# A change to a kernel

A Trainium2 kernel in Tile. Each change is traced through the code before it is run; then its result is given, and at the end why.

## The inputs

From the reference program:

~~~python
D_MODEL = 1024
BATCH = 1
SEQ = 512
DEPTH = 1
CHUNK = 64
EPS = 1e-6
LRU_WIDTH = D_MODEL
LRU_HEADS = 8
LRU_HEAD_DIM = LRU_WIDTH // LRU_HEADS
LRU_CONV = 4
LRU_C = 8.0
CONV_WIDTH = D_MODEL
CONV_GROUPS = 8
CONV_K = 3
N_BRANCHES = 2
IN_COLS = 2 * LRU_WIDTH + 3 * CONV_WIDTH + N_BRANCHES * D_MODEL
PEER_HEADS = 8
PEER_NKEYS = 128
PEER_N = PEER_NKEYS * PEER_NKEYS
PEER_DKEY = 256
PEER_HALF = PEER_DKEY // 2
PEER_TOPK = 16
PEER_BLOCK = 128
kernel_name = "hybrid_rglru_shortconv_peer"
_drawn_inputs = setup_inputs
def setup_inputs(seed: int = 0) -> dict:
    key = jax.random.key(seed)
    ks = jax.random.split(key, 20)
    f = jnp.float32
    L = DEPTH
    def nrm(k, shape, scale):
        return jax.random.normal(k, shape, f) * scale
    x = nrm(ks[0], (BATCH, SEQ, D_MODEL), 1.0)
    norm1_g = 1.0 + nrm(ks[1], (L, D_MODEL), 0.02)
    w_in = nrm(ks[2], (L, D_MODEL, IN_COLS), D_MODEL ** -0.5)
    conv_a_w = nrm(ks[3], (L, LRU_CONV, LRU_WIDTH), LRU_CONV ** -0.5)
    conv_a_b = nrm(ks[4], (L, LRU_WIDTH), 0.01)
    w_a = nrm(ks[5], (L, LRU_HEADS, LRU_HEAD_DIM, LRU_HEAD_DIM), LRU_HEAD_DIM ** -0.5)
    b_a = nrm(ks[6], (L, LRU_WIDTH), 0.01)
    w_x = nrm(ks[7], (L, LRU_HEADS, LRU_HEAD_DIM, LRU_HEAD_DIM), LRU_HEAD_DIM ** -0.5)
    b_x = nrm(ks[8], (L, LRU_WIDTH), 0.01)
    a_init = jax.random.uniform(ks[9], (L, LRU_WIDTH), f, 0.9, 0.999)
    sig = a_init ** (1.0 / LRU_C)
    lru_lambda = jnp.log(sig) - jnp.log1p(-sig)
    conv_b_w = nrm(ks[10], (L, CONV_K, CONV_WIDTH), CONV_K ** -0.5)
    w_out = nrm(ks[11], (L, D_MODEL, D_MODEL), D_MODEL ** -0.5)
    norm2_g = 1.0 + nrm(ks[12], (L, D_MODEL), 0.02)
    peer_wq = nrm(ks[13], (L, D_MODEL, PEER_HEADS * PEER_DKEY), D_MODEL ** -0.5)
    peer_subkeys = nrm(ks[14], (L, PEER_HEADS, 2, PEER_NKEYS, PEER_HALF), PEER_HALF ** -0.5)
    peer_u = nrm(ks[15], (L, PEER_N, D_MODEL), D_MODEL ** -0.5)
    peer_v = nrm(ks[16], (L, PEER_N, D_MODEL), PEER_HEADS ** -0.5)
    final_g = 1.0 + nrm(ks[17], (D_MODEL,), 0.02)
    return {"x": x, "norm1_g": norm1_g, "w_in": w_in, "conv_a_w": conv_a_w, "conv_a_b": conv_a_b,
            "w_a": w_a, "b_a": b_a, "w_x": w_x, "b_x": b_x, "lru_lambda": lru_lambda,
            "conv_b_w": conv_b_w, "w_out": w_out, "norm2_g": norm2_g, "peer_wq": peer_wq,
            "peer_subkeys": peer_subkeys, "peer_u": peer_u, "peer_v": peer_v, "final_g": final_g}
def setup_inputs(seed=0):
    import zlib
    import numpy as np
    out = dict(_drawn_inputs(seed))
    spreads = {}
    factors = {'b_a': 51.297, 'b_x': 38.198, 'final_g': 8.238}
    for name, (base, spread) in spreads.items():
        noise = np.random.default_rng([zlib.crc32(name.encode()), seed]).standard_normal(out[name].shape)
        drawn = base * np.exp(spread * noise) if base else spread * noise
        out[name] = __import__('jax').numpy.asarray(drawn.astype(out[name].dtype))
    for name, factor in factors.items():
        out[name] = (out[name] * factor).astype(out[name].dtype)
    return out
~~~

## The kernel

This version passes the check below.

~~~python
from contextlib import ExitStack, contextmanager
import concourse.bass as bass
import concourse.tile as tile
from concourse import mybir
from concourse.masks import make_identity
from concourse._compat import with_exitstack
F32 = mybir.dt.float32
F32R = mybir.dt.float32r
F16 = mybir.dt.float16
I32 = mybir.dt.int32
U32 = mybir.dt.uint32
AF = mybir.ActivationFunctionType
ALU = mybir.AluOpType
AX = mybir.AxisListType
P = 128
S = 512
D = 1024
KD = D // P
NTT = S // P
HEADS = 8
TOPK = 16
NKEY = 128
NDT = NTT - 1
TD = NDT * P
TG = TD - P
EPS = 1e-6
LRU_C = 8.0
GSC = 16384.0
NEG = -3.0e38
CROWS = [16 // (a + 1) for a in range(16)]
NC = sum(CROWS)
CGROUPS = [(0, 1, 16), (1, 1, 8), (2, 1, 5), (3, 1, 4), (4, 1, 3), (5, 3, 2), (8, 8, 1)]
OC = 8
AHEAD = 6
SPILL = 54
OB = 2
HST = (0,0,0)+(1,)*13+(1,2,2,2)
HB = (6, 6, 0)
HX = (14, 15, 16)
HPRE = 2
WARM = 0
PSEC = 0
WT0 = 2
WTN = 8
HPRO = 1
HPRO2 = 2
GSTEP = (1, 0, 0)
OPOOL = ()
SB = 3
RB = 6
DR = 3
GTAIL = 0.5
LATE = 2
GLEFT = 3
GR = 3
TWO = ("xa", "xc", "cv", "hh", "yb", "gga", "sma")
@with_exitstack
def tile_block(ctx: ExitStack, tc: tile.TileContext, x, w_in, vecs, w_ax, w_out, n2row, w_q, skT,
               uT, u_tab, v_tab, frow, out, dbg=None):
    nc = tc.nc
    sync, act, dve, pool, pe = nc.sync, nc.scalar, nc.vector, nc.gpsimd, nc.tensor
    const = ctx.enter_context(tc.tile_pool(name="const", bufs=1))
    strm = ctx.enter_context(tc.tile_pool(name="strm", bufs=1))
    ps = ctx.enter_context(tc.tile_pool(name="ps", bufs=1, space=bass.MemoryType.PSUM))
    dram = ctx.enter_context(tc.tile_pool(name="dram", bufs=1, space=bass.MemoryType.DRAM))
    def ps_a(name):
        return ps.tile([P, 512], F32, tag="a", name=name, bufs=2)
    def ps_b(name):
        return ps.tile([P, 512], F32, tag="b", name=name, bufs=6)
    ident = const.tile([P, P], F32, name="ident")
    make_identity(nc, ident)
    vec = const.tile([P, 13, KD], F32, name="vec")
    one = const.tile([P, 1], F32, name="one")
    dve.memset(one, 1.0)
    act.activation(one, one, AF.Sqrt)
    x2d = dram.tile([NTT, P, D], F32, name="x2d")
    @contextmanager
    def pinned():
        bb = nc.cur_bb.bb
        n0 = len(bb.instructions)
        yield
        last = {}
        for ins in bb.instructions[n0:]:
            e = ins.engine
            if e in last and e != mybir.EngineType.SP:
                tc.add_manual_dep(ins, last[e].name, mybir.DependencyInfo(
                    mybir.DependencyClass.NoSync, mybir.DependencyReason.DATA), reason="order")
            last[e] = ins
    def dump(name, ap):
        if dbg is not None and name in dbg:
            sync.dma_start(dbg[name], ap)
    def load(src, name, nsub=None):
        raw = strm.tile([P, D], F32, tag="raw", name=f"raw_{name}", bufs=RB)
        dst = raw if nsub is None else raw.rearrange("p (a b) -> p a b", a=nsub)
        sync.dma_start(dst, src)
        return raw
    def split(raw, name, lo_eng, pl=None):
        hi = (pl or strm).tile([P, D], F32R, tag="hi", name=f"hi_{name}", bufs=SB)
        lo = (pl or strm).tile([P, D], F32R, tag="lo", name=f"lo_{name}", bufs=SB)
        act.activation(hi, raw, AF.Copy)
        lo_eng.tensor_tensor(lo, raw, hi, op=ALU.subtract)
        return hi, lo
    def load_split(src, name, lo_eng, nsub=None):
        return split(load(src, name, nsub), name, lo_eng)
    def sumsq(src, dst, pl, name):
        junk = pl.tile([P, D], F32, tag="junk", name=f"nj_{name}", bufs=1)
        act.activation(junk[:, :src.shape[1]], src, AF.Square, accum_out=dst)
    def rstd_of(ss, pl, name):
        n = ss.shape[1]
        ms, y, w = [pl.tile([P, n], F32, tag=f"nst{n}{m}", name=f"nst{m}_{name}", bufs=2) for m in range(3)]
        dve.tensor_scalar(ms, ss, 1.0 / D, EPS, op0=ALU.mult, op1=ALU.add)
        act.activation(y, ms, AF.Sqrt)
        dve.reciprocal(y, y)
        dve.tensor_tensor(w, y, y, op=ALU.mult)
        dve.tensor_tensor(w, w, ms, op=ALU.mult)
        dve.tensor_scalar(w, w, -0.5, 1.5, op0=ALU.mult, op1=ALU.add)
        dve.tensor_tensor(y, y, w, op=ALU.mult)
        return y
    def turn(t, src, r, pts, pl, name):
        dg = pl.tile([P, P], F32, tag="dg", name=f"dg_{name}", bufs=NTT)
        dve.tensor_scalar(dg, ident, r, None, op0=ALU.mult)
        for k in range(KD):
            pe.matmul(pts[k][:, t * P:(t + 1) * P], src[:, k * P:(k + 1) * P], dg, start=True, stop=True)
    def turn_out(pts, g_row, hi, lo):
        for k in range(KD):
            g = vec[:, g_row, k:k + 1]
            act.activation(hi[:, k, :], pts[k], AF.Copy, scale=g)
            dve.scalar_tensor_tensor(lo[:, k, :], pts[k], g, hi[:, k, :], op0=ALU.mult, op1=ALU.subtract)
    def turn_ps(name):
        return [(ps_a if k < 2 else ps_b)(f"pt_{name}_{k}") for k in range(KD)]
    def mm3(pt, wh, wl, xh, xl, ks, start=True, stop=True):
        n = len(ks)
        for m, k in enumerate(ks):
            pe.matmul(pt, wh(k), xh(k), start=start and m == 0, stop=False)
            pe.matmul(pt, wh(k), xl(k), start=False, stop=False)
            pe.matmul(pt, wl(k), xh(k), start=False, stop=stop and m == n - 1)
    a1h = const.tile([P, KD, S], F32R, name="a1h")
    a1l = const.tile([P, KD, S], F32R, name="a1l")
    with ExitStack() as fctx:
        fp = fctx.enter_context(tc.tile_pool(name="fp", bufs=1))
        xs = []
        for t in range(NTT):
            xt = fp.tile([P, D], F32, name=f"x{t}")
            sync.dma_start(xt, x[t * P:(t + 1) * P, :])
            xs.append(xt)
        sync.dma_start(vec, vecs)
        sp = fp.tile([P, KD], F32, name="sp")
        def section(s, c):
            hi, lo = in0.pop() if in0 else load_split(w_in[s * KD + c], f"in{s}_{c}", pool if c * 7 + s < PSEC else dve)
            pt = ps_a(f"pin{s}_{c}") if s % 2 else ps_b(f"pin{s}_{c}")
            mm3(pt, lambda k: hi[:, k * P:(k + 1) * P], lambda k: lo[:, k * P:(k + 1) * P],
                lambda k: a1h[:, k, :], lambda k: a1l[:, k, :], range(KD))
            return pt
        ss1 = fp.tile([P, NTT], F32, name="ss1")
        pts = turn_ps("n1")
        with pinned():
            for n in range(WARM):
                pe.transpose(pts[n % 2][:, :P], ident, ident)
            for t in range(NTT):
                sumsq(xs[t], ss1[:, t:t + 1], fp, f"n1_{t}")
                turn(t, xs[t], rstd_of(ss1[:, t:t + 1], fp, f"n1_{t}"), pts, fp, f"n1_{t}")
            raw = load(w_in[0], "in0_0")
            in0 = [split(raw, "in0_0", dve)]
            turn_out(pts, 11, a1h, a1l)
            pin0 = section(0, 0)
            lam = vec[:, 7, :]
            ab = fp.tile([P, KD], F32, name="sp_ab")
            y = fp.tile([P, KD], F32, name="sp_y")
            z = fp.tile([P, KD], F32, name="sp_z")
            z2 = fp.tile([P, KD], F32, name="sp_z2")
            q = fp.tile([P, KD], F32, name="sp_q")
            act.activation(ab, lam, AF.Abs)
            act.activation(y, ab, AF.Exp, scale=-1.0)
            dve.tensor_scalar(z, y, 2.0, None, op0=ALU.add)
            dve.reciprocal(z, z)
            dve.tensor_tensor(z, z, y, op=ALU.mult)
            dve.tensor_tensor(z2, z, z, op=ALU.mult)
            dve.tensor_scalar(q, z2, 1.0 / 19, 1.0 / 17, op0=ALU.mult, op1=ALU.add)
            for m in (15, 13, 11, 9, 7, 5, 3, 1):
                dve.tensor_tensor(q, q, z2, op=ALU.mult)
                dve.tensor_scalar(q, q, 1.0 / m, None, op0=ALU.add)
            dve.tensor_tensor(q, q, z, op=ALU.mult)
            dve.tensor_scalar(ab, lam, -1.0, 0.0, op0=ALU.mult, op1=ALU.max)
            dve.scalar_tensor_tensor(sp, q, 2.0, ab, op0=ALU.mult, op1=ALU.add)
            dve.tensor_scalar(sp, sp, LRU_C / 2.0, None, op0=ALU.mult)
        ml = fp.tile([P, KD, S], F32R, name="ml")
        mh = fp.tile([P, KD, S], F32R, tag="mh", name="mh", bufs=1)
        def tmp(name, shape=None, dt=F32):
            tag = name.split("_")[0]
            return fp.tile(shape or [P, S], dt, tag=tag, name=name, bufs=2 if tag in TWO else 1)
        def v(row, c):
            return vec[:, row, c:c + 1]
        for c in range(KD):
            pxa = section(0, c) if c else pin0
            xa = tmp(f"xa_{c}", [P, S + 3])
            dve.memset(xa[:, 0:3], 0.0)
            act.activation(xa[:, 3:], pxa, AF.Copy)
            xc = tmp(f"xc_{c}")
            dve.tensor_scalar(xc, xa[:, 0:S], v(0, c), v(4, c), op0=ALU.mult, op1=ALU.add)
            for j in range(1, 4):
                dve.scalar_tensor_tensor(xc, xa[:, j:j + S], v(j, c), xc, op0=ALU.mult, op1=ALU.add)
            xch = tmp(f"xch_{c}", dt=F32R)
            xcl = tmp(f"xcl_{c}", dt=F32R)
            act.activation(xch, xc, AF.Copy)
            dve.tensor_tensor(xcl, xc, xch, op=ALU.subtract)
            wax = tmp(f"wax_{c}", [P, 2, P])
            sync.dma_start(wax, w_ax[c])
            waxh = tmp(f"waxh_{c}", [P, 2, P], F32R)
            waxl = tmp(f"waxl_{c}", [P, 2, P], F32R)
            act.activation(waxh, wax, AF.Copy)
            dve.tensor_tensor(waxl, wax, waxh, op=ALU.subtract)
            pga = section(1, c)
            gga = tmp(f"gga_{c}")
            act.activation(gga, pga, AF.Gelu_apprx_tanh)
            pcb = section(4, c)
            cbs = tmp(f"cbs_{c}")
            act.activation(cbs, pcb, AF.Copy)
            pgt = []
            for g in range(2):
                pt = ps_b(f"pgt{g}_{c}")
                mm3(pt, lambda k: waxh[:, g, :], lambda k: waxl[:, g, :],
                    lambda k: xch, lambda k: xcl, [0])
                pgt.append(pt)
            rg = tmp(f"rg_{c}")
            ig = tmp(f"ig_{c}")
            act.activation(rg, pgt[0], AF.Sigmoid, bias=v(5, c))
            act.activation(ig, pgt[1], AF.Sigmoid, bias=v(6, c))
            th = tmp(f"th_{c}")
            act.activation(th, rg, AF.Tanh, scale=sp[:, c:c + 1])
            sq = tmp(f"sq_{c}")
            act.activation(sq, th, AF.Sqrt)
            rc = tmp(f"rc_{c}")
            dve.tensor_scalar(rc, th, 1.0, None, op0=ALU.add)
            dve.reciprocal(rc, rc)
            aa = tmp(f"aa_{c}")
            dve.tensor_scalar(aa, th, -1.0, 1.0, op0=ALU.mult, op1=ALU.add)
            dve.tensor_tensor(aa, aa, rc, op=ALU.mult)
            dve.scalar_tensor_tensor(sq, sq, 2.0, rc, op0=ALU.mult, op1=ALU.mult)
            dve.tensor_tensor(ig, ig, xc, op=ALU.mult)
            dve.tensor_tensor(sq, sq, ig, op=ALU.mult)
            hh = tmp(f"hh_{c}")
            dve.tensor_tensor_scan(hh, aa, sq, initial=0.0, op0=ALU.mult, op1=ALU.add)
            dve.tensor_tensor(hh, hh, gga, op=ALU.mult)
            pvb = section(2, c)
            cv = tmp(f"cv_{c}", [P, S + 2])
            dve.memset(cv[:, 0:2], 0.0)
            dve.tensor_tensor(cv[:, 2:], pvb, cbs, op=ALU.mult)
            yb = tmp(f"yb_{c}")
            dve.tensor_scalar(yb, cv[:, 0:S], v(8, c), None, op0=ALU.mult)
            for j in range(1, 3):
                dve.scalar_tensor_tensor(yb, cv[:, j:j + S], v(8 + j, c), yb, op0=ALU.mult, op1=ALU.add)
            pbb = section(3, c)
            dve.tensor_tensor(yb, pbb, yb, op=ALU.mult)
            pma = section(5, c)
            sma = tmp(f"sma_{c}")
            act.activation(sma, pma, AF.Sigmoid)
            pmb = section(6, c)
            smb = tmp(f"smb_{c}")
            act.activation(smb, pmb, AF.Sigmoid)
            dve.tensor_tensor(hh, hh, sma, op=ALU.mult)
            dve.tensor_tensor(yb, yb, smb, op=ALU.mult)
            dve.tensor_tensor(hh, hh, yb, op=ALU.add)
            act.activation(mh[:, c, :], hh, AF.Copy)
            dve.tensor_tensor(ml[:, c, :], hh, mh[:, c, :], op=ALU.subtract)
        ss2 = fp.tile([P, 2, NTT], F32, name="ss2")
        t0 = const.tile([P, D], F32, name="t0")
        n2b = fp.tile([P, D], F32, name="n2b")
        sync.dma_start(n2b, n2row.partition_broadcast(P))
        def out_mm(pt, w, kp, t):
            hi, lo = w
            mm3(pt, lambda k: mh[:, k, t * P:(t + 1) * P], lambda k: ml[:, k, t * P:(t + 1) * P],
                lambda k: hi[:, (k % 2) * 512:(k % 2 + 1) * 512], lambda k: lo[:, (k % 2) * 512:(k % 2 + 1) * 512],
                [2 * kp, 2 * kp + 1], start=kp == 0, stop=kp == 3)
        def out_add(pt, h, t):
            sl = slice(h * 512, (h + 1) * 512)
            dve.tensor_tensor(xs[t][:, sl], pt, xs[t][:, sl], op=ALU.add)
            sumsq(xs[t][:, sl], ss2[:, h, t:t + 1], fp, f"n2_{h}_{t}")
        for h in range(2):
            pts = [ps_b(f"po{h}_{t}") for t in range(NTT)]
            held = []
            for kp in range(4):
                src = w_out[kp * 256:(kp + 1) * 256, h * 512:(h + 1) * 512].rearrange("(a p) d -> p a d", p=P)
                w = load_split(src, f"out{h}_{kp}", dve, nsub=2)
                if h == 1 and kp >= 2:
                    held.append((kp, w))
                    continue
                for t in range(NTT):
                    out_mm(pts[t], w, kp, t)
            for t in range(NTT):
                for kp, w in held:
                    out_mm(pts[t], w, kp, t)
                out_add(pts[t], h, t)
            if h == 0:
                act.activation(one, ss2[:, 0, 0:1], AF.Sqrt)
        pts = turn_ps("n2")
        for t in range(NTT):
            dve.tensor_tensor(ss2[:, 0, t:t + 1], ss2[:, 0, t:t + 1], ss2[:, 1, t:t + 1], op=ALU.add)
            r = rstd_of(ss2[:, 0, t:t + 1], fp, f"n2_{t}")
            turn(t, xs[t], r, pts, fp, f"n2_{t}")
            if t == 0:
                dve.scalar_tensor_tensor(t0, xs[0], r, n2b, op0=ALU.mult, op1=ALU.mult)
        turn_out(pts, 12, a1h, a1l)
        for t in range(NTT):
            act.dma_start(x2d[t], xs[t])
            dump(f"x2_{t}", xs[t])
    gp = ctx.enter_context(tc.tile_pool(name="gp", bufs=1))
    eall = gp.tile([P, NTT, P], F32, name="eall")
    gall = gp.tile([P, NTT, P], F32, name="gall")
    ei0 = gp.tile([P, P], I32, name="ei0")
    w0 = gp.tile([P, P], F32, name="w0")
    d0 = gp.tile([P, P], F32, name="d0")
    ha = ctx.enter_context(tc.tile_pool(name="ha", bufs=1))
    gidx = {}
    rpool = [(gp, GR)]
    gcnt = [0]
    def gather(tab, n, name):
        ix = gidx.get(name, ei0[:, n:n + 1])
        rp, nb = rpool[gcnt[0] % len(rpool)]
        gcnt[0] += 1
        rows = rp.tile([P, D], F32, tag="rows", name=name, bufs=nb)
        ins = pool.indirect_dma_start(out=rows, out_offset=None, in_=tab,
                                in_offset=bass.IndirectOffsetOnAxis(ap=ix, axis=0))
        tc.keep_in_program_order(ins)
        return rows
    dq = []
    def gather_u(n):
        rows = gather(u_tab, n, f"ru{n}")
        dq.append(lambda: dve.scalar_tensor_tensor(rows, rows, 1.0, t0, op0=ALU.mult, op1=ALU.mult,
                                                   accum_out=d0[:, n:n + 1]))
    def drain(left):
        while len(dq) > left:
            dq.pop(0)()
    def gather_w(h):
        hs = slice(h * TOPK, (h + 1) * TOPK)
        act.activation(w0[:, hs], d0[:, hs], AF.Gelu_apprx_tanh)
        dve.tensor_tensor(w0[:, hs], w0[:, hs], gall[:, 0, hs], op=ALU.mult)
    def gather_v(n):
        rows = gather(v_tab, n, f"rv{n}")
        dq.append(lambda: dve.scalar_tensor_tensor(acc0, rows, w0[:, n:n + 1], acc0, op0=ALU.mult, op1=ALU.add))
    hg = {}
    hn = 0
    def h_tile(i, lo_eng):
        hi, lo = load_split(uT[i], f"u{i}", lo_eng)
        h_act(i, h_mm(i, hi, lo))
    def h_mm(i, hi, lo):
        pt = ps_a(f"ph{i}")
        mm3(pt[:, :TD], lambda k: hi[:, k * P:(k + 1) * P], lambda k: lo[:, k * P:(k + 1) * P],
            lambda k: a1h[:, k, P:], lambda k: a1l[:, k, P:], range(KD))
        return pt
    def h_act(i, pt):
        g = ha.tile([P, TD], F32, tag="hg", name=f"hg{i}", bufs=AHEAD)
        act.activation(g, pt[:, :TD], AF.Gelu_apprx_tanh)
        if i >= NKEY - SPILL:
            act.dma_start(hd[i - (NKEY - SPILL)], g)
        else:
            hg[i] = g
    def h_get(i):
        if i not in hg:
            hg[i] = ha.tile([P, TD], F32, tag="hg", name=f"hr{i}", bufs=AHEAD)
            sync.dma_start(hg[i], hd[i - (NKEY - SPILL)])
        return hg[i]
    hd = dram.tile([max(SPILL, 1), P, TD], F32, name="hd")
    hord = list(range(NKEY - SPILL, NKEY)) + list(range(NKEY - SPILL))
    nlag = SPILL + AHEAD
    gd = dram.tile([P, P, TG], F32, name="gd")
    pend = []
    def flush():
        while pend:
            h_act(*pend.pop(0))
    def h_load():
        nonlocal hn
        if hn < nlag:
            raws.append((hord[hn], load(uT[hord[hn]], f"u{hord[hn]}")))
            hn += 1
    def h_split(pl=None):
        here = sum(1 for e in nxt if e[2] is None)
        if here < 3 - (pl is not None):
            pl = None
        elif pl is None or len(nxt) - here >= 3:
            return
        if raws:
            i, raw = raws.pop(0)
            nxt.append((i, split(raw, f"u{i}", pool, pl), pl))
    def h_run():
        if nxt:
            i, (hi, lo), _ = nxt.pop(0)
            pend.append((i, h_mm(i, hi, lo)))
    raws, nxt = [], []
    def h_turn(n):
        for _ in range(n):
            if len(raws) < 2:
                h_load()
            h_run()
            h_split()
            flush()
    order = pinned()
    order.__enter__()
    with ExitStack() as qctx:
        qp = qctx.enter_context(tc.tile_pool(name="qp", bufs=1))
        ic = qp.tile([P, NC, TOPK], F16, name="ic")
        pool.iota(ic, pattern=[[1, NC], [0, TOPK]], base=0, channel_multiplier=0, allow_small_or_imprecise_dtypes=True)
        def top16(items, w, nm):
            mrs = []
            for vals, idx, src in items:
                dve.max(vals[:, 0:8], src)
            for vals, idx, src in items:
                dve.max_index(idx[:, 0:8], vals[:, 0:8], src)
            for n, (vals, idx, src) in enumerate(items):
                mr = qp.tile([P, P], F32, tag="mr", name=f"mr_{nm}_{n}", bufs=NTT)
                dve.match_replace(out=mr[:, :w], in_to_replace=vals[:, 0:8], in_values=src, imm_value=NEG)
                mrs.append(mr)
            for mr, (vals, idx, src) in zip(mrs, items):
                dve.max(vals[:, 8:16], mr[:, :w])
            for mr, (vals, idx, src) in zip(mrs, items):
                dve.max_index(idx[:, 8:16], vals[:, 8:16], mr[:, :w])
        def cand(dst, a, b, eng):
            c0 = 0
            for (r0, nr, w) in CGROUPS:
                o = dst[:, :, c0:c0 + nr * w].rearrange("p t (r w) -> p t r w", r=nr)
                i0 = a[:, :, r0:r0 + nr].unsqueeze(3).to_broadcast([P, NTT, nr, w])
                i1 = b[:, :, 0:w].unsqueeze(2).to_broadcast([P, NTT, nr, w])
                eng.tensor_tensor(o, i0, i1, op=ALU.add)
                c0 += nr * w
        skh = qp.tile([P, 2 * HEADS, NKEY], F32R, name="skh")
        skl = qp.tile([P, 2 * HEADS, NKEY], F32R, name="skl")
        NM = 2 * HEADS
        qraw, qsp, pqs, qhl, pcs = {}, {}, {}, {}, {}
        hv = {}
        def q_load(m):
            if m < NM:
                qraw[m] = load(w_q[m], f"q{m}")
        def q_split(m):
            if m < NM:
                qsp[m] = split(qraw[m], f"q{m}", dve if m == 0 else pool, qp if m > 1 else None)
        def q_mm(m):
            hi, lo = qsp.pop(m)
            pqs[m] = ps_a(f"pq{m}")
            mm3(pqs[m], lambda k: hi[:, k * P:(k + 1) * P], lambda k: lo[:, k * P:(k + 1) * P],
                lambda k: a1h[:, k, :], lambda k: a1l[:, k, :], range(KD))
        def q_hl(m):
            qh = qp.tile([P, S], F32R, tag="qh", name=f"qh{m}", bufs=2)
            ql = qp.tile([P, S], F32R, tag="ql", name=f"ql{m}", bufs=2)
            act.activation(qh, pqs[m], AF.Copy)
            dve.tensor_tensor(ql, pqs[m], qh, op=ALU.subtract)
            qhl[m] = (qh, ql)
        def sc_mm(m):
            qh, ql = qhl.pop(m)
            psc = ps_b(f"psc{m}")
            mm3(psc, lambda k: skh[:, m, :], lambda k: skl[:, m, :], lambda k: qh, lambda k: ql, [0])
            scs = qp.tile([P, S], F32, tag="scs", name=f"scs{m}", bufs=2)
            act.activation(scs, psc, AF.Copy)
            pcs[m] = scs
        def sc_tr(m):
            scs = pcs[m]
            pcs[m] = ps_b(f"pc{m}")
            for t in range(NTT):
                pe.transpose(pcs[m][:, t * P:(t + 1) * P], scs[:, t * P:(t + 1) * P], ident)
        def sc_top(m):
            h, p2 = divmod(m, 2)
            if p2 == 0:
                hv[h] = dict(
                    st=qp.tile([P, 2, NTT, TOPK], F32, tag="st", name=f"st{h}", bufs=2),
                    si=qp.tile([P, 2, NTT, TOPK], U32, tag="si", name=f"si{h}", bufs=2))
            pc = pcs.pop(m)
            top16([(hv[h]["st"][:, p2, t, :], hv[h]["si"][:, p2, t, :], pc[:, t * P:(t + 1) * P])
                   for t in range(NTT)], P, f"s{m}")
        def head_cand(h):
            v_ = hv[h]
            st, si = v_["st"], v_["si"]
            sf = qp.tile([P, 2, NTT, TOPK], F32, tag="sf", name=f"sf{h}", bufs=2)
            dve.tensor_copy(sf, si)
            dve.tensor_scalar(sf[:, 0], sf[:, 0], float(NKEY), None, op0=ALU.mult)
            cv = qp.tile([P, NTT, NC], F32, tag="cv", name=f"cv{h}", bufs=2)
            ce = v_["ce"] = qp.tile([P, NTT, NC], F32, tag="ce", name=f"ce{h}", bufs=3)
            cand(cv, st[:, 0], st[:, 1], dve)
            cand(ce, sf[:, 0], sf[:, 1], pool)
            be = v_["be"] = qp.tile([P, NTT, TOPK], F32, tag="be", name=f"be{h}", bufs=3)
            po = qp.tile([P, NTT, TOPK], U32, tag="po", name=f"po{h}", bufs=2)
            pf = v_["pf"] = qp.tile([P, NTT, TOPK], F16, tag="pf", name=f"pf{h}", bufs=2)
            top16([(be[:, t, :], po[:, t, :], cv[:, t, :]) for t in range(NTT)], NC, f"c{h}")
            dve.tensor_copy(pf, po)
            dve.tensor_tensor(gall[:, :, h * TOPK:(h + 1) * TOPK], be, be[:, :, 0:1].to_broadcast([P, NTT, TOPK]),
                              op=ALU.subtract)
        def head_eq(h):
            v_ = hv[h]
            v_["ev"] = []
            for t in range(NTT):
                eq = qp.tile([P, NC, TOPK], F16, tag="eq", name=f"eq{h}_{t}", bufs=3)
                ev = qp.tile([P, NC, TOPK], F32, tag="ev", name=f"ev{h}_{t}", bufs=7)
                dve.tensor_tensor(eq, ic, v_["pf"][:, t, :].unsqueeze(1).to_broadcast([P, NC, TOPK]), op=ALU.is_equal)
                v_["ev"].append((eq, ev))
        def head_mul(h, ts, eng=None):
            for t in ts:
                eq, ev = hv[h]["ev"][t]
                (eng or pool).tensor_tensor(ev, eq, hv[h]["ce"][:, t, :].unsqueeze(2).to_broadcast([P, NC, TOPK]), op=ALU.mult)
        def gates():
            gv = gall.rearrange("p t (h k) -> p (t h) k", h=HEADS)
            sm = qp.tile([P, NTT * HEADS], F32, name="sm")
            act.activation(gall, gall, AF.Exp)
            dve.tensor_reduce(sm, gv, op=ALU.add, axis=AX.X)
            dve.reciprocal(sm, sm)
            dve.tensor_tensor(gv, gv, sm.unsqueeze(2).to_broadcast([P, NTT * HEADS, TOPK]), op=ALU.mult)
        def head_sum(h):
            v_ = hv.pop(h)
            hs = slice(h * TOPK, (h + 1) * TOPK)
            for t in (1, 2, 3, 0):
                dve.tensor_reduce(eall[:, t, hs], v_["ev"][t][1].rearrange("p c k -> p k c"), op=ALU.add, axis=AX.X)
            dve.tensor_copy(ei0[:, hs], eall[:, 0, hs])
        q_load(0)
        q_load(1)
        q_split(0)
        q_split(1)
        for m in range(2):
            raw = load(skT[:, m * HEADS:(m + 1) * HEADS, :], f"sk{m}", nsub=HEADS)
            rv = raw.rearrange("p (a b) -> p a b", a=HEADS)
            msl = slice(m * HEADS, (m + 1) * HEADS)
            act.activation(skh[:, msl, :], rv, AF.Copy)
            dve.tensor_tensor(skl[:, msl, :], rv, skh[:, msl, :], op=ALU.subtract)
        q_load(2)
        for s_ in range(NM + 4):
            q_load(s_ + 3)
            q_split(s_ + 2)
            if s_ == 1:
                for _ in range(HPRE):
                    h_load()
                    h_split()
            if s_ < NM:
                q_mm(s_)
            if 0 <= s_ - 1 < NM:
                sc_mm(s_ - 1)
            if 0 <= s_ - 2 < NM:
                sc_top(s_ - 2)
            h, odd = divmod(s_ - 3, 2)
            if odd == 0:
                if 0 <= h < HEADS:
                    head_cand(h)
                if 0 <= h - 1 < HEADS - 1:
                    head_mul(h - 1, (2, 3))
                if h == HEADS:
                    gates()
                    head_sum(h - 1)
            else:
                if h == HEADS - 1:
                    head_sum(h - 1)
                    head_eq(h)
                    head_mul(h, (1, 0))
                    head_mul(h, (2, 3), dve)
                else:
                    if 0 <= h < HEADS:
                        head_eq(h)
                        head_mul(h, (0, 1))
                    if 0 <= h - 1 < HEADS - 1:
                        head_sum(h - 1)
            if s_ < NM:
                q_hl(s_)
            if s_ in HX:
                while len(raws) < 2:
                    h_load()
                h_split(qp)
            h_turn(HST[s_])
            if 0 <= s_ - 1 < NM:
                sc_tr(s_ - 1)
    dump("eall", eall)
    dump("gall", gall)
    gsched = []
    for h in range(HEADS):
        for n in range(h * TOPK, (h + 1) * TOPK):
            gsched.append((gather_u, n))
        if h > 0:
            gsched.append((gather_w, h - 1))
            for n in range((h - 1) * TOPK, h * TOPK):
                gsched.append((gather_v, n))
    gsched.append((gather_w, HEADS - 1))
    for n in range((HEADS - 1) * TOPK, HEADS * TOPK):
        gsched.append((gather_v, n))
    gpos = [0]
    def gather_release(n, i):
        names, p = [], gpos[0]
        while len(names) < n and p < len(gsched):
            f, a = gsched[p]
            if f is not gather_w:
                names.append(("ru" if f is gather_u else "rv") + str(a))
            p += 1
        if names:
            t = dp.tile([P, 4], I32, tag="eix", name=f"eix{i}", bufs=4)
            for m, nm in enumerate(names):
                c = int(nm[2:])
                tc.keep_in_program_order(act.activation(t[:, m:m + 1], eall[:, 0, c:c + 1], AF.Copy))
                gidx[nm] = t[:, m:m + 1]
    def gather_steps(n, left=0):
        while n > 0 and gpos[0] < len(gsched):
            f, a = gsched[gpos[0]]
            f(a)
            drain(left)
            gpos[0] += 1
            if f is not gather_w:
                n -= 1
    sp = ctx.enter_context(tc.tile_pool(name="sp", bufs=1))
    with ExitStack() as gctx:
        op = gctx.enter_context(tc.tile_pool(name="op", bufs=1))
        io = op.tile([P, P, OC], F16, name="io")
        pool.iota(io, pattern=[[1, P], [0, OC]], base=0, channel_multiplier=0, allow_small_or_imprecise_dtypes=True)
        if True:
            h_turn(HPRO)
            pte = ps_b("pte")
            ptg = ps_b("ptg")
            for t in range(NDT):
                pe.transpose(pte[:, t * P:(t + 1) * P], eall[:, 1 + t, :], ident)
                pe.transpose(ptg[:, t * P:(t + 1) * P], gall[:, 1 + t, :], ident)
            ei = op.tile([P, TD], I32, name="ei")
            e2 = op.tile([P, TD], I32, name="e2")
            i16 = op.tile([P, TD], F16, name="i16")
            j16 = op.tile([P, TD], F16, name="j16")
            gs = op.tile([P, TD], F32, name="gs")
            g1 = op.tile([P, TD], F16, name="g1")
            g2 = op.tile([P, TD], F16, name="g2")
            dve.tensor_copy(ei, pte[:, :TD])
            dve.tensor_scalar(e2, ei, 7, None, op0=ALU.arith_shift_right)
            dve.tensor_copy(i16, e2)
            dve.tensor_scalar(e2, ei, NKEY - 1, None, op0=ALU.bitwise_and)
            dve.tensor_copy(j16, e2)
            dve.tensor_scalar(gs, ptg[:, :TD], GSC, None, op0=ALU.mult)
            dve.tensor_copy(g1, gs)
            dve.tensor_tensor(g2, gs, g1, op=ALU.subtract)
            h_turn(HPRO2)
            for t_ in range(NDT):
                stg = sp.tile([P, P, P], F32, tag="stg", name=f"stg{t_}", bufs=1)
                for s_ in range(P // OC):
                    sub = t_ * (P // OC) + s_
                    ts = slice(sub * OC, (sub + 1) * OC)
                    def bc(tl):
                        return tl[:, ts].unsqueeze(1).to_broadcast([P, P, OC])
                    oj, oi, o1, o2 = [op.tile([P, P, OC], F16, tag=n, name=f"{n}_{sub}", bufs=OB)
                                      for n in ("oj", "oi", "o1", "o2")]
                    dve.tensor_tensor(oi, io, bc(i16), op=ALU.is_equal)
                    dve.tensor_tensor(oj, io, bc(j16), op=ALU.is_equal)
                    (pool if sub % 4 in OPOOL else dve).tensor_tensor(o1, oi, bc(g1), op=ALU.mult)
                    dve.tensor_tensor(o2, oi, bc(g2), op=ALU.mult)
                    for q4 in range(OC // 4):
                        pg = ps_b(f"pg{sub}_{q4}")
                        for t in range(4):
                            o = pg[:, t * P:(t + 1) * P]
                            pe.matmul(o, oj[:, :, q4 * 4 + t], o1[:, :, q4 * 4 + t], start=True, stop=False)
                            pe.matmul(o, oj[:, :, q4 * 4 + t], o2[:, :, q4 * 4 + t], start=False, stop=True)
                        tt = s_ * OC + q4 * 4
                        act.activation(stg[:, :, tt:tt + 4], pg.rearrange("p (t i) -> p i t", t=4), AF.Copy)
                    if s_ % 2 == 0:
                        for _ in range(2 if s_ >= 8 else 1):
                            if len(raws) < RB:
                                h_load()
                        flush()
                        h_split()
                    if s_ % 2 == 1:
                        h_run()
                        gather_steps(GSTEP[(sub // 2) % len(GSTEP)], 2)
                if t_ < NDT - 1:
                    for q4 in range(4):
                        sl = slice(q4 * 32, (q4 + 1) * 32)
                        sync.dma_start(gd[sl, :, t_ * P:(t_ + 1) * P].rearrange("i j t -> j i t"), stg[:, sl, :])
                for m in range(HB[t_]):
                    if len(raws) < RB:
                        h_load()
                    flush()
                    h_split()
                    h_run()
            while nxt or raws:
                flush()
                h_split()
                h_run()
            drain(0)
            flush()
    order.__exit__(None, None, None)
    dp = ctx.enter_context(tc.tile_pool(name="dp", bufs=1))
    rpool.append((dp, DR))
    acc0 = dp.tile([P, D], F32, name="acc0")
    dve.memset(acc0, 0.0)
    accs = [[ps_b(f"acc{t}_{h}") for h in range(2)] for t in range(NDT)]
    gdone = sum(1 for f, _ in gsched[:gpos[0]] if f is not gather_w)
    ng = 2 * P - gdone
    wts = [WT0 if i < WTN else 2 if i < NKEY - nlag else GTAIL if i < NKEY - 4 else 0 for i in range(NKEY)]
    pace, done = [], 0
    for i in range(NKEY):
        want = -(-ng * sum(wts[:i + 1]) // sum(wts))
        pace.append(int(want) - done)
        done = int(want)
    x2s = []
    ssf = dp.tile([P, NTT, 2], F32, name="ssf")
    ssg = dp.tile([P, NTT], F32, name="ssg")
    def finish(t):
        x2 = x2s[t]
        for h in range(2):
            hsl = slice(h * 512, (h + 1) * 512)
            if t == 0:
                dve.tensor_tensor(x2[:, hsl], x2[:, hsl], acc0[:, hsl], op=ALU.add)
            else:
                dve.scalar_tensor_tensor(x2[:, hsl], accs[t - 1][h], 1.0 / GSC, x2[:, hsl],
                                         op0=ALU.mult, op1=ALU.add)
            act.activation(x2s[-1][:, hsl], x2[:, hsl], AF.Square, accum_out=ssf[:, t, h:h + 1])
        dve.tensor_tensor(ssg[:, t:t + 1], ssf[:, t, 0:1], ssf[:, t, 1:2], op=ALU.add)
        r = rstd_of(ssg[:, t:t + 1], dp, f"nf_{t}")
        for h in range(2):
            hsl = slice(h * 512, (h + 1) * 512)
            dve.scalar_tensor_tensor(x2[:, hsl], x2[:, hsl], r, fgb[:, hsl], op0=ALU.mult, op1=ALU.mult)
            sync.dma_start(out[t * P:(t + 1) * P, hsl], x2[:, hsl])
    def v_mm(i, t, hi, lo, wh, wl):
        ts = slice(t * P, (t + 1) * P)
        first, last = i == 0, i == NKEY - 1
        for h in range(2):
            hsl = slice(h * 512, (h + 1) * 512)
            pe.matmul(accs[t][h], wh[:, ts], hi[:, hsl], start=first, stop=False)
            pe.matmul(accs[t][h], wh[:, ts], lo[:, hsl], start=False, stop=False)
        for h in range(2):
            hsl = slice(h * 512, (h + 1) * 512)
            pe.matmul(accs[t][h], wl[:, ts], hi[:, hsl], start=False, stop=last)
    late = []
    vr = {}
    fgb = None
    for i in range(NKEY):
        raw = vr.pop(i) if i in vr else load(v_tab[i * P:(i + 1) * P, :], f"v{i}")
        hi, lo = split(raw, f"v{i}", dve)
        gt = dp.tile([P, TG], F32, tag="gt", name=f"gt{i}", bufs=4)
        sync.dma_start(gt, gd[i])
        wf = dp.tile([P, TD], F32, tag="wf", name=f"wf{i}", bufs=2)
        wh = dp.tile([P, TD], F32R, tag="wh", name=f"wh{i}", bufs=3)
        wl = dp.tile([P, TD], F32R, tag="wl", name=f"wl{i}", bufs=3)
        hv_ = h_get(i)
        dve.tensor_tensor(wf[:, :TG], gt, hv_[:, :TG], op=ALU.mult)
        dve.tensor_tensor(wf[:, TG:], stg[:, i, :], hv_[:, TG:], op=ALU.mult)
        act.activation(wh, wf, AF.Copy)
        dve.tensor_tensor(wl, wf, wh, op=ALU.subtract)
        if i < NKEY - LATE:
            for t in range(NDT):
                v_mm(i, t, hi, lo, wh, wl)
        else:
            late.append((hi, lo, wh, wl))
        if hn < NKEY:
            h_tile(hord[hn], dve)
            hn += 1
        gather_release(pace[i], i)
        gather_steps(pace[i], GLEFT)
        if i == NKEY - LATE - 1:
            for j in range(i + 1, NKEY):
                vr[j] = load(v_tab[j * P:(j + 1) * P, :], f"v{j}")
            x2s.extend(load(x2d[t], f"x2s{t}") for t in range(NTT))
            fgb = dp.tile([P, D], F32, tag="rows", name="fgb", bufs=DR)
            sync.dma_start(fgb, frow.partition_broadcast(P))
            x2s.append(dp.tile([P, D], F32, tag="rows", name="junk", bufs=DR))
            drain(0)
            finish(0)
    for t in range(NDT):
        for m, a in enumerate(late):
            v_mm(NKEY - LATE + m, t, *a)
        finish(t + 1)
def _layout(inp):
    import numpy as np
    a = {k: np.asarray(v) for k, v in inp.items()}
    c = np.ascontiguousarray
    vecs = np.concatenate([a["conv_a_w"][0], a["conv_a_b"], a["b_a"], a["b_x"], a["lru_lambda"],
                           a["conv_b_w"][0], a["norm1_g"], a["norm2_g"]], axis=0)
    return {
        "x": c(a["x"][0]),
        "w_in": c(a["w_in"][0].reshape(KD, P, 56, P).transpose(2, 1, 0, 3)).reshape(56, P, D),
        "vecs": c(vecs.reshape(13, KD, P).transpose(2, 0, 1)),
        "w_ax": c(np.stack([a["w_a"][0], a["w_x"][0]], axis=2)),
        "w_out": c(a["w_out"][0]),
        "n2row": c(a["norm2_g"]),
        "w_q": c(a["peer_wq"][0].reshape(KD, P, 16, P).transpose(2, 1, 0, 3)).reshape(16, P, D),
        "skT": c(a["peer_subkeys"][0].reshape(16, NKEY, P).transpose(2, 0, 1)),
        "uT": c(a["peer_u"][0].reshape(NKEY, P, KD, P).transpose(0, 3, 2, 1)).reshape(NKEY, P, D),
        "u_tab": c(a["peer_u"][0]),
        "v_tab": c(a["peer_v"][0]),
        "frow": c(a["final_g"].reshape(1, D)),
    }
_INS = ["x", "w_in", "vecs", "w_ax", "w_out", "n2row", "w_q", "skT", "uT", "u_tab", "v_tab", "frow"]
def kernel(**inputs):
    import concourse.bacc as _bacc
    import concourse.tile as _tile
    from concourse import mybir as _mybir
    from concourse.bass_utils import run_bass_kernel_spmd as _run
    nc = _bacc.Bacc("TRN2", target_bir_lowering=False, num_devices=1)
    lay = _layout(inputs)
    arrays, args = {}, []
    for name in _INS:
        arrays[f"in_{name}_dram"] = lay[name]
        args.append(nc.dram_tensor(f"in_{name}_dram", lay[name].shape, _mybir.dt.from_np(lay[name].dtype),
                                   kind="ExternalInput").ap())
    args.append(nc.dram_tensor("out_0_dram", (S, D), F32, kind="ExternalOutput").ap())
    with _tile.TileContext(nc) as tc:
        tile_block(tc, *args)
    r = _run(nc, [arrays], core_ids=[0])
    return r.results[0]["out_0_dram"].reshape(1, S, D)
~~~

## The check

Each version is built for the chip and then run in the instruction-level simulator with its race detector on. The run must end, and the outputs must be finite and agree with the reference within bounds. A version can fail by a data race, a semaphore race, a deadlock, NaN or inf, wrong values, a read of memory that it has not written, or a refusal by the build. The simulator fills memory that was never written with NaN and refuses most reads of bytes that still belong to an earlier tile. Tile gives a tile its slot at its first write; tiles of one tag take their slots in the order in which the code first writes them, while other ready work may be reordered; a deadlock over slots is found when the kernel is built. The race detector takes semaphore waits and drains, with what follows from them, as order. Queue order serves between TensorE's matmuls and transposes, except in the row-tile case below; on another engine it does not order a compute instruction's write after an earlier compute instruction's read, whatever the distance. It also counts as data races, when nothing orders them, two engines on one PSUM bank and 32-partition quadrant, reads included; two matmuls from different row tiles of one tiling mode into one bank and quadrant; and two Pool instructions in which different Q7 cores both read or both write the same 16 partitions, the cores being counted from each operand's start partition. A wait on an engine's compute instruction covers its earlier compute instructions. Most reads of SBUF or PSUM bytes last written under another tensor's name are refused, padding included.

## Change 1, to the kernel above

~~~diff
--- before.py
+++ after.py
@@ -38,8 +38,7 @@
 HB = (6, 6, 0)
 HX = (14, 15, 16)
 HPRE = 2
-WARM = 0
-PSEC = 0
+WARM = 28
 WT0 = 2
 WTN = 8
 HPRO = 1
@@ -105,14 +104,15 @@
     def sumsq(src, dst, pl, name):
         junk = pl.tile([P, D], F32, tag="junk", name=f"nj_{name}", bufs=1)
         act.activation(junk[:, :src.shape[1]], src, AF.Square, accum_out=dst)
-    def rstd_of(ss, pl, name):
+    def rstd_of(ss, pl, name, mid=None):
         n = ss.shape[1]
         ms, y, w = [pl.tile([P, n], F32, tag=f"nst{n}{m}", name=f"nst{m}_{name}", bufs=2) for m in range(3)]
         dve.tensor_scalar(ms, ss, 1.0 / D, EPS, op0=ALU.mult, op1=ALU.add)
         act.activation(y, ms, AF.Sqrt)
+        if mid is not None:
+            mid()
         dve.reciprocal(y, y)
-        dve.tensor_tensor(w, y, y, op=ALU.mult)
-        dve.tensor_tensor(w, w, ms, op=ALU.mult)
+        dve.scalar_tensor_tensor(w, y, ms, y, op0=ALU.mult, op1=ALU.mult)
         dve.tensor_scalar(w, w, -0.5, 1.5, op0=ALU.mult, op1=ALU.add)
         dve.tensor_tensor(y, y, w, op=ALU.mult)
         return y
@@ -146,11 +146,23 @@
         sync.dma_start(vec, vecs)
         sp = fp.tile([P, KD], F32, name="sp")
         def section(s, c):
-            hi, lo = in0.pop() if in0 else load_split(w_in[s * KD + c], f"in{s}_{c}", pool if c * 7 + s < PSEC else dve)
+            hi, lo = ins.pop((s, c)) if (s, c) in ins else load_split(w_in[s * KD + c], f"in{s}_{c}", dve)
             pt = ps_a(f"pin{s}_{c}") if s % 2 else ps_b(f"pin{s}_{c}")
             mm3(pt, lambda k: hi[:, k * P:(k + 1) * P], lambda k: lo[:, k * P:(k + 1) * P],
                 lambda k: a1h[:, k, :], lambda k: a1l[:, k, :], range(KD))
             return pt
+        def tmp(name, shape=None, dt=F32):
+            tag = name.split("_")[0]
+            return fp.tile(shape or [P, S], dt, tag=tag, name=name, bufs=2 if tag in TWO else 1)
+        def wax_split(c):
+            wax = tmp(f"wax_{c}", [P, 2, P])
+            sync.dma_start(wax, w_ax[c])
+            waxh = tmp(f"waxh_{c}", [P, 2, P], F32R)
+            waxl = tmp(f"waxl_{c}", [P, 2, P], F32R)
+            act.activation(waxh, wax, AF.Copy)
+            dve.tensor_tensor(waxl, wax, waxh, op=ALU.subtract)
+            return waxh, waxl
+        ins = {}
         ss1 = fp.tile([P, NTT], F32, name="ss1")
         pts = turn_ps("n1")
         with pinned():
@@ -159,10 +171,13 @@
             for t in range(NTT):
                 sumsq(xs[t], ss1[:, t:t + 1], fp, f"n1_{t}")
                 turn(t, xs[t], rstd_of(ss1[:, t:t + 1], fp, f"n1_{t}"), pts, fp, f"n1_{t}")
-            raw = load(w_in[0], "in0_0")
-            in0 = [split(raw, "in0_0", dve)]
+            raws = [load(w_in[s_ * KD], f"in{s_}_0") for s_ in (0, 1, 4)]
+            ins[0, 0] = split(raws[0], "in0_0", dve)
+            ins[1, 0] = split(raws[1], "in1_0", pool)
             turn_out(pts, 11, a1h, a1l)
             pin0 = section(0, 0)
+            wax0 = wax_split(0)
+            ins[4, 0] = split(raws[2], "in4_0", dve)
             lam = vec[:, 7, :]
             ab = fp.tile([P, KD], F32, name="sp_ab")
             y = fp.tile([P, KD], F32, name="sp_y")
@@ -185,9 +200,6 @@
             dve.tensor_scalar(sp, sp, LRU_C / 2.0, None, op0=ALU.mult)
         ml = fp.tile([P, KD, S], F32R, name="ml")
         mh = fp.tile([P, KD, S], F32R, tag="mh", name="mh", bufs=1)
-        def tmp(name, shape=None, dt=F32):
-            tag = name.split("_")[0]
-            return fp.tile(shape or [P, S], dt, tag=tag, name=name, bufs=2 if tag in TWO else 1)
         def v(row, c):
             return vec[:, row, c:c + 1]
         for c in range(KD):
@@ -203,12 +215,7 @@
             xcl = tmp(f"xcl_{c}", dt=F32R)
             act.activation(xch, xc, AF.Copy)
             dve.tensor_tensor(xcl, xc, xch, op=ALU.subtract)
-            wax = tmp(f"wax_{c}", [P, 2, P])
-            sync.dma_start(wax, w_ax[c])
-            waxh = tmp(f"waxh_{c}", [P, 2, P], F32R)
-            waxl = tmp(f"waxl_{c}", [P, 2, P], F32R)
-            act.activation(waxh, wax, AF.Copy)
-            dve.tensor_tensor(waxl, wax, waxh, op=ALU.subtract)
+            waxh, waxl = wax_split(c) if c else wax0
             pga = section(1, c)
             gga = tmp(f"gga_{c}")
             act.activation(gga, pga, AF.Gelu_apprx_tanh)
@@ -286,20 +293,46 @@
                     continue
                 for t in range(NTT):
                     out_mm(pts[t], w, kp, t)
+            if h == 0:
+                for t in range(NTT):
+                    out_add(pts[t], h, t)
+                act.activation(one, ss2[:, 0, 0:1], AF.Sqrt)
+        xhs = {}
+        def norm2(t):
+            out_add(pts[t], 1, t)
+            dve.tensor_tensor(ss2[:, 0, t:t + 1], ss2[:, 0, t:t + 1], ss2[:, 1, t:t + 1], op=ALU.add)
+            r = rstd_of(ss2[:, 0, t:t + 1], fp, f"n2_{t}")
+            xhs[t] = [tmp(f"{('xc', 'hh', 'yb', 'gga')[t]}_n2{h}") for h in range(2)]
+            dve.tensor_scalar(xhs[t][0], xs[t][:, :512], r, None, op0=ALU.mult)
+            act.activation(xhs[t][1], xs[t][:, 512:], AF.Copy, scale=r)
+        pt2 = []
+        def flip2(t):
+            if t % 2 == 0:
+                pt2.extend((ps_b if t else (ps_a if m < 2 else ps_b))(f"pt_n2_{t}_{m}") for m in range(4))
+            for k in range(KD):
+                c0 = (k // 4) * 256 + (t % 2) * P
+                pe.transpose(pt2[t // 2 * 4 + k % 4][:, c0:c0 + P], xhs[t][k // 4][:, (k % 4) * P:(k % 4 + 1) * P], ident)
+        def evac2(u):
+            for k in range(KD):
+                g = vec[:, 12, k:k + 1]
+                tok = slice(u * 256, (u + 1) * 256)
+                pt = pt2[u * 4 + k % 4][:, (k // 4) * 256:(k // 4 + 1) * 256]
+                act.activation(a1h[:, k, tok], pt, AF.Copy, scale=g)
+                dve.scalar_tensor_tensor(a1l[:, k, tok], pt, g, a1h[:, k, tok], op0=ALU.mult, op1=ALU.subtract)
+        with pinned():
             for t in range(NTT):
                 for kp, w in held:
                     out_mm(pts[t], w, kp, t)
-                out_add(pts[t], h, t)
-            if h == 0:
-                act.activation(one, ss2[:, 0, 0:1], AF.Sqrt)
-        pts = turn_ps("n2")
-        for t in range(NTT):
-            dve.tensor_tensor(ss2[:, 0, t:t + 1], ss2[:, 0, t:t + 1], ss2[:, 1, t:t + 1], op=ALU.add)
-            r = rstd_of(ss2[:, 0, t:t + 1], fp, f"n2_{t}")
-            turn(t, xs[t], r, pts, fp, f"n2_{t}")
-            if t == 0:
-                dve.scalar_tensor_tensor(t0, xs[0], r, n2b, op0=ALU.mult, op1=ALU.mult)
-        turn_out(pts, 12, a1h, a1l)
+                norm2(t)
+                if t == 2:
+                    flip2(0)
+            flip2(1)
+            flip2(2)
+            flip2(3)
+            evac2(0)
+            evac2(1)
+        for h in range(2):
+            pool.tensor_tensor(t0[:, h * 512:(h + 1) * 512], xhs[0][h], n2b[:, h * 512:(h + 1) * 512], op=ALU.mult)
         for t in range(NTT):
             act.dma_start(x2d[t], xs[t])
             dump(f"x2_{t}", xs[t])
@@ -421,10 +454,9 @@
                 i1 = b[:, :, 0:w].unsqueeze(2).to_broadcast([P, NTT, nr, w])
                 eng.tensor_tensor(o, i0, i1, op=ALU.add)
                 c0 += nr * w
-        skh = qp.tile([P, 2 * HEADS, NKEY], F32R, name="skh")
-        skl = qp.tile([P, 2 * HEADS, NKEY], F32R, name="skl")
+        sks = qp.tile([P, 2 * HEADS, NKEY], F32, name="sks")
         NM = 2 * HEADS
-        qraw, qsp, pqs, qhl, pcs = {}, {}, {}, {}, {}
+        qraw, qsp, pqs, qsb, pcs = {}, {}, {}, {}, {}
         hv = {}
         def q_load(m):
             if m < NM:
@@ -437,24 +469,15 @@
             pqs[m] = ps_a(f"pq{m}")
             mm3(pqs[m], lambda k: hi[:, k * P:(k + 1) * P], lambda k: lo[:, k * P:(k + 1) * P],
                 lambda k: a1h[:, k, :], lambda k: a1l[:, k, :], range(KD))
-        def q_hl(m):
-            qh = qp.tile([P, S], F32R, tag="qh", name=f"qh{m}", bufs=2)
-            ql = qp.tile([P, S], F32R, tag="ql", name=f"ql{m}", bufs=2)
-            act.activation(qh, pqs[m], AF.Copy)
-            dve.tensor_tensor(ql, pqs[m], qh, op=ALU.subtract)
-            qhl[m] = (qh, ql)
+        def q_out(m):
+            qs = qp.tile([P, S], F32, tag="qs", name=f"qs{m}", bufs=2)
+            act.activation(qs, pqs.pop(m), AF.Copy)
+            qsb[m] = qs
         def sc_mm(m):
-            qh, ql = qhl.pop(m)
-            psc = ps_b(f"psc{m}")
-            mm3(psc, lambda k: skh[:, m, :], lambda k: skl[:, m, :], lambda k: qh, lambda k: ql, [0])
-            scs = qp.tile([P, S], F32, tag="scs", name=f"scs{m}", bufs=2)
-            act.activation(scs, psc, AF.Copy)
-            pcs[m] = scs
-        def sc_tr(m):
-            scs = pcs[m]
+            qs = qsb.pop(m)
             pcs[m] = ps_b(f"pc{m}")
             for t in range(NTT):
-                pe.transpose(pcs[m][:, t * P:(t + 1) * P], scs[:, t * P:(t + 1) * P], ident)
+                pe.matmul(pcs[m][:, t * P:(t + 1) * P], qs[:, t * P:(t + 1) * P], sks[:, m, :], start=True, stop=True)
         def sc_top(m):
             h, p2 = divmod(m, 2)
             if p2 == 0:
@@ -510,12 +533,7 @@
         q_load(1)
         q_split(0)
         q_split(1)
-        for m in range(2):
-            raw = load(skT[:, m * HEADS:(m + 1) * HEADS, :], f"sk{m}", nsub=HEADS)
-            rv = raw.rearrange("p (a b) -> p a b", a=HEADS)
-            msl = slice(m * HEADS, (m + 1) * HEADS)
-            act.activation(skh[:, msl, :], rv, AF.Copy)
-            dve.tensor_tensor(skl[:, msl, :], rv, skh[:, msl, :], op=ALU.subtract)
+        sync.dma_start(sks, skT)
         q_load(2)
         for s_ in range(NM + 4):
             q_load(s_ + 3)
@@ -552,14 +570,12 @@
                     if 0 <= h - 1 < HEADS - 1:
                         head_sum(h - 1)
             if s_ < NM:
-                q_hl(s_)
+                q_out(s_)
             if s_ in HX:
                 while len(raws) < 2:
                     h_load()
                 h_split(qp)
             h_turn(HST[s_])
-            if 0 <= s_ - 1 < NM:
-                sc_tr(s_ - 1)
     dump("eall", eall)
     dump("gall", gall)
     gsched = []
~~~

### Trace

1. The diff, hunk by hunk:
- `WARM` goes from 0 to 28 and `PSEC` is removed.
- `rstd_of` gains `mid`, and two DVE ops become one `scalar_tensor_tensor`.
- `section` takes its operands from a dict `ins`. `tmp` moves up, and `wax_split` is new.
- Three `w_in` blocks (s = 0, 1, 4) are loaded and split inside the first `pinned()`, using tags raw, hi and lo.
- The main loop uses `wax0` for c = 0.
- The second norm becomes `norm2`, `flip2` and `evac2`, using PSUM tags a and b and SBUF tags xc, hh, yb, gga. `t0` moves to Pool.
- `skh`/`skl` become `sks`, `q_hl` becomes `q_out`, and `sc_mm` writes token-major scores directly. `sc_tr` is gone.

2. Warm-up. `pe.transpose(pts[n % 2][:, :P], ident, ident)` writes pts[0] and pts[1], both F32, from F32. The first `turn` then writes columns 0:128 with `start=True`. Could warm-up values remain? `start=True` overwrites, and PE writes land in issue order. Nothing reads the banks before `turn_out`, by which time t = 0..3 have filled all 512 columns. Closed.

3. `rstd_of`. The new op is `(y * ms) * y`, with `ms` as the scalar, which must be [P,1]. The callers pass `ss1[:, t:t + 1]`, `ss2[:, 0, t:t + 1]` and `ssg[:, t:t + 1]`, so n = 1 every time. Output `w` aliases no input, and `mid` is None in every printed call. The value is the same Newton step.

4. Names. Is `ins` or `raws` clobbered? The `ins` in `pinned` and in `gather` are locals of those functions. The outer `raws` holds three tiles, then `raws, nxt = [], []` rebinds it before any `h_load` runs. No other line uses `PSEC`. `section` reads `ins` only after `ins = {}`.

5. Hi/lo slots, SB = 3. First writes run in0, in1, in4, which takes all three slots. The next user is `section(2,0)`, which needs in0's slot, freed by `section(0, 0)` inside the pinned block. `section(1,0)` and `section(4,0)` pop their entries before `section(2,0)`. At c = 1 the dict is empty and every section loads. Raw tiles number three against RB = 6. No cycle.

6. Pinned order of block one. ACT runs the sumsq/sqrt ops, hi in0, hi in1, eight turn_out copies, waxh, hi in4, then `ab`. Each needs only DMAs or earlier work. SP carries x, vecs, three loads and `w_ax[0]`, all into fresh slots. The in1 lo runs on Pool from SBUF to SBUF, which is legal. The wax tags have one buffer each, so c = 1's write waits for c = 0's gate matmuls, which precede it.

7. Second norm, control flow. For h = 0 `held` is empty, so running `out_add` directly gives the old sequence. After h = 1, `pts` holds po1_0..3 and `held` holds kp 2 and 3; nothing rebinds either before `norm2`. `out_add(pts[t], 1, t)` comes first, so both halves of xs[t] and both ss2 entries exist before `r`.

8. PSUM slots. Tag b has six. po1_0..3 hold at most four when `flip2(0)` runs, after t = 2. It creates two a tiles (m = 0, 1) and two b tiles, making at most six. `flip2(2)` needs four more b slots: these are po1_0..3's, freed by `out_add` for t = 0..3. PE order is out_mm 0, 1, 2, flip2(0), out_mm 3, flip2(1), flip2(2), flip2(3). DVE order places out_add(3) before evac2. Could flip2(2) wait on anything behind it? Only on out_add(3), whose producer out_mm 3 precedes it. Closed.

9. Indices. For t = 3, k = 6: c0 = 256 + 128 = 384, tile pt2[4 + 2], source xhs[3][1][:, 256:384], which is feature column 768 = 6·128. `evac2(1)` with k = 6 reads pt2[6][:, 256:512] into tokens 256:512, so t = 3 sits in its second half. For t = 0, k = 0: tile 0, column 0. All eight k and both token tiles are covered, so no unwritten column is read.

10. Bank sharing in `evac2`. For k = 4 ACT reads pt2[0] while DVE may still read k = 0 there. Is that a bank race? Overlapping reads from two engines are a collision, as the Trainium skill's PSUM page states. Both accesses are to one tile in one bank, though, and Tile's bank tracker serializes any same-bank pair of two engines within a tensor. The resulting waits follow program order and make no cycle. All transposes of a tile precede its evacuation, so PE does not overlap either.

11. xhs storage. Tags xc, hh, yb, gga are all in `TWO`, so each has two buffers of [P,512] F32, the same shape as before. Each tag is asked for exactly two tiles. Their earlier users (c = 6, 7) are finished by the mh/ml writes. `r` uses tag nst11 with two buffers: t = 2's write waits for t = 0's DVE and ACT scaling, both earlier in their queues.

12. `t0` on Pool takes xhs[0][h] and n2b, all in SBUF, starting at partition 0, with disjoint halves. Both Q7 mappings agree, and the readers are tracked DVE ops. The value is x·r·g as before.

13. a1h/a1l are rewritten for all k and tokens. Earlier `section` matmul reads are tracked, and each a1l write follows its own a1h write.

14. Scores. `sks` is [P,16,128] F32, filled by one DMA from `skT` of shape [128,16,128]. `qs` is [dim, token]; `matmul(pc, qs[:, tP:..], sks[:, m, :])` gives [token, key], the layout `sc_top` expected after the old transpose. Four one-matmul groups share a bank in disjoint columns, each with `start=True`, so cleared bits harm nothing. Both operands are plain fp32, as in `turn`, so precision should not drop below the three-term split.

15. Timing by step. At s_ = 0, q_out(0) makes qs0. At s_ = 1, sc_mm(0) pops it. At s_ = 2, sc_top(0) pops pcs[0]. At s_ = 16, sc_mm(15) runs; at 17, sc_top(15). With qs at two buffers, q_out(2) needs qs0's slot, freed by sc_mm(0). Tag a: pq(s) is freed by q_out(s), ahead of h_turn's flush on ACT, so ph tiles still alternate. The removed scs copies and transposes took only their own waits with them.

16. Space. qp loses skh and skl (16 KiB together), qh, ql and scs, and gains sks (8 KiB) and qs (4 KiB). fp adds no tag. It shrinks overall.

17. Weighing: no fault survived. The riskiest new access is ACT and DVE reading two halves of one pt2 bank in `evac2`, closed by the same-tile bank serialization. The residual doubt is slight rounding change ahead of the top-16 choice. The forecast is a pass.

Verdict before the run: it passes the check (chance of passing: 88 in 100).

### Result

The version passed the check.

## Why change 1 passed

A near version deadlocked:

~~~text
DeadlockException: Deadlock detected!
Tile hi_q1_2957 (needed by I-2959, InstActivation from kernel.py::99) is waiting for a slot of tag 'hi' of pool 'strm' (bufs=3); all of that tag's slots are held by hi_out1_2_2741, hi_out1_3_2747, hi_q0_2953.
Tile raw_q5_3047 (needed by I-3048, InstDMACopy from kernel.py::94) is waiting for a slot of tag 'raw' of pool 'strm' (bufs=6); all of that tag's slots are held by raw_q1_2951, raw_q2_2962, raw_q3_2964, raw_q4_2997, raw_u74_3003, raw_u75_3009.
[cut]
~~~

From that version to this one:

~~~diff
--- before.py
+++ after.py
@@ -306,7 +306,18 @@
             dve.tensor_scalar(xhs[t][0], xs[t][:, :512], r, None, op0=ALU.mult)
             act.activation(xhs[t][1], xs[t][:, 512:], AF.Copy, scale=r)
+        pt2 = []
         def flip2(t):
+            if t % 2 == 0:
+                pt2.extend((ps_b if t else (ps_a if m < 2 else ps_b))(f"pt_n2_{t}_{m}") for m in range(4))
             for k in range(KD):
-                pe.transpose(pt2[k][:, t * P:(t + 1) * P], xhs[t][k // 4][:, (k % 4) * P:(k % 4 + 1) * P], ident)
+                c0 = (k // 4) * 256 + (t % 2) * P
+                pe.transpose(pt2[t // 2 * 4 + k % 4][:, c0:c0 + P], xhs[t][k // 4][:, (k % 4) * P:(k % 4 + 1) * P], ident)
+        def evac2(u):
+            for k in range(KD):
+                g = vec[:, 12, k:k + 1]
+                tok = slice(u * 256, (u + 1) * 256)
+                pt = pt2[u * 4 + k % 4][:, (k // 4) * 256:(k // 4 + 1) * 256]
+                act.activation(a1h[:, k, tok], pt, AF.Copy, scale=g)
+                dve.scalar_tensor_tensor(a1l[:, k, tok], pt, g, a1h[:, k, tok], op0=ALU.mult, op1=ALU.subtract)
         with pinned():
             for t in range(NTT):
@@ -315,12 +326,10 @@
                 norm2(t)
                 if t == 2:
-                    pt2 = [(ps_a if k < 2 else ps_b)(f"pt_n2_{k}") for k in range(KD)]
                     flip2(0)
-            for t in range(1, NTT):
-                flip2(t)
-            for k in range(KD):
-                g = vec[:, 12, k:k + 1]
-                act.activation(a1h[:, k, :], pt2[k], AF.Copy, scale=g)
-                dve.scalar_tensor_tensor(a1l[:, k, :], pt2[k], g, a1h[:, k, :], op0=ALU.mult, op1=ALU.subtract)
+            flip2(1)
+            flip2(2)
+            flip2(3)
+            evac2(0)
+            evac2(1)
         for h in range(2):
             pool.tensor_tensor(t0[:, h * 512:(h + 1) * 512], xhs[0][h], n2b[:, h * 512:(h + 1) * 512], op=ALU.mult)
~~~

The place most easily broken is PSUM slots inside the second `pinned()`. Tag "b" has `bufs=6`, and four are held by po1_0..3 until `out_add(pts[t], 1, t)` reads each.

The near version, at t == 2, made all eight `pt_n2_{k}` tiles at once and had `flip2(0)` write all eight: two of tag "a", six of tag "b". Those six need every "b" slot, including po1_3's. po1_3 is released only after `out_mm(pts[3], ...)`, which the pinned PE order puts behind `flip2(0)`. That is a cycle.

The cut message does not print a PSUM line, but its "hi" line fits: hi_out1_2 and hi_out1_3 are the held kp 2 and 3 operands, still waiting for the last `out_mm`, so hi_q1 gets no slot. The raw_q5 line likely backs up behind the same stall.

Here `pt2.extend((ps_b if t else (ps_a if m < 2 else ps_b))(...) for m in range(4))` makes four tiles for each pair of token tiles, and `c0` packs two token tiles and two k into each bank. `flip2(0)` takes two "a" and two "b" slots, so 4 + 2 = 6 fits. `flip2(2)` takes four more "b" after `out_mm` for t = 3, when po1_0..3 can be freed. That a slot is given at first write is in the check's text; that it is freed only after the last access is how Tile releases a tile.

The trace in hindsight. The forecast was right. Step 8 decided it: it counted 4 + 2 = 6 slots of tag "b" and placed out_mm 3 before `flip2(2)`.

Step 16 is right that "fp adds no tag", but "It shrinks overall" holds only of the SBUF total; read of fp it is false. The removed `turn_ps("n2")` path reused existing tags, so fp is unchanged rather than smaller; the shrinkage is in qp. There skh and skl (16 KiB), qh and ql (8 KiB) and scs (4 KiB) become sks (8 KiB) and qs (4 KiB): 28 to 12 KiB.

Step 10 rests on Tile's same-bank serialization, which the Tile notes state. The pass settles step 17's doubt about rounding ahead of the top-16 choice for this check only; the chip was not run.

To carry over. When transposes are moved ahead of remaining matmuls under a pinned engine order, count the PSUM slots their first writes need against those still held by accumulators whose last matmul comes later in that order.
